# A change to a kernel

A Trainium2 kernel in Tile. Each change is traced through the code before it is run; then its result is given, and at the end why.

## The inputs

From the reference program:

~~~python
D_MODEL = 2048
BATCH = 1
SEQ = 512
DEPTH = 1
CTX_LEN = 256
GRID_W = 64
HEAD_DIM = 128
ATT_W = (3 * D_MODEL) // 4
N_Q_HEADS = ATT_W // HEAD_DIM
N_KV_HEADS = 4
Q_PER_KV = N_Q_HEADS // N_KV_HEADS
KV_W = N_KV_HEADS * HEAD_DIM
FNET_W = D_MODEL // 4
N_FNET_GROUPS = 4
FNET_GROUP = FNET_W // N_FNET_GROUPS
ROPE_THETA = 10000.0
ROPE_AXIS_DIM = HEAD_DIM // 2
ROPE_NFREQ = ROPE_AXIS_DIM // 2
Q_BLOCK = 128
EPS = 1e-6
OFF_Q = 0
OFF_K = OFF_Q + ATT_W
OFF_V = OFF_K + KV_W
OFF_ZA = OFF_V + KV_W
OFF_UB = OFF_ZA + ATT_W
OFF_ZB = OFF_UB + FNET_W
OFF_GA = OFF_ZB + FNET_W
OFF_GB = OFF_GA + D_MODEL
IN_W = OFF_GB + D_MODEL
R_ZA = 0
R_UB = OFF_UB - OFF_ZA
R_ZB = OFF_ZB - OFF_ZA
R_GA = OFF_GA - OFF_ZA
R_GB = OFF_GB - OFF_ZA
kernel_name = "hybrid_gqa_fnet_gated_dit_block"
_drawn_inputs = setup_inputs
def setup_inputs(seed: int = 0) -> dict:
    key = jax.random.key(seed)
    ks = jax.random.split(key, 16)
    f32 = jnp.float32
    nrm = lambda k, shape, s: jax.random.normal(k, shape, f32) * s
    return {
        "x": nrm(ks[0], (BATCH, SEQ, D_MODEL), 1.0),
        "c": nrm(ks[1], (BATCH, D_MODEL), 1.0),
        "ctx": nrm(ks[2], (BATCH, CTX_LEN, D_MODEL), 1.0),
        "c_ctx": nrm(ks[3], (D_MODEL,), 1.0),
        "w_ada": nrm(ks[4], (DEPTH, D_MODEL, 3 * D_MODEL), D_MODEL ** -0.5),
        "b_ada": nrm(ks[5], (DEPTH, 3 * D_MODEL), 0.01),
        "norm_g": 1.0 + nrm(ks[6], (DEPTH, D_MODEL), 0.01),
        "w_in": nrm(ks[7], (DEPTH, D_MODEL, IN_W), D_MODEL ** -0.5),
        "q_norm_g": 1.0 + nrm(ks[8], (DEPTH, HEAD_DIM), 0.01),
        "k_norm_g": 1.0 + nrm(ks[9], (DEPTH, HEAD_DIM), 0.01),
        "w_proj_a": nrm(ks[10], (DEPTH, ATT_W, D_MODEL), ATT_W ** -0.5),
        "w_proj_b": nrm(ks[11], (DEPTH, FNET_W, D_MODEL), FNET_W ** -0.5),
        "w_out": nrm(ks[12], (DEPTH, D_MODEL, D_MODEL), D_MODEL ** -0.5),
        "final_g": 1.0 + nrm(ks[13], (D_MODEL,), 0.01),
    }
def setup_inputs(seed=0):
    import zlib
    import numpy as np
    out = dict(_drawn_inputs(seed))
    spreads = {}
    factors = {'ctx': 5.043,
     'b_ada': 8.0,
     'norm_g': 8.0,
     'q_norm_g': 8.0,
     'k_norm_g': 8.0,
     'final_g': 5.567}
    for name, (base, spread) in spreads.items():
        noise = np.random.default_rng([zlib.crc32(name.encode()), seed]).standard_normal(out[name].shape)
        drawn = base * np.exp(spread * noise) if base else spread * noise
        out[name] = __import__('jax').numpy.asarray(drawn.astype(out[name].dtype))
    for name, factor in factors.items():
        out[name] = (out[name] * factor).astype(out[name].dtype)
    return out
~~~

## The kernel

This version passes the check below. Parts that the changes do not touch are left out, as marked.

~~~python
from contextlib import ExitStack
import numpy as np
import concourse.bass as bass
import concourse.tile as tile
from concourse import mybir
from concourse._compat import with_exitstack
from concourse.masks import make_identity
F32 = mybir.dt.float32
F32R = mybir.dt.float32r
ACT = mybir.ActivationFunctionType
ALU = mybir.AluOpType
AX = mybir.AxisListType
PSUM = bass.MemoryType.PSUM
DRAM = bass.MemoryType.DRAM
P = 128
D = 2048
T = 512
C = 256
KK = D // P
HD = 128
NH = 12
NKV = 4
GQ = NH // NKV
NKEY = T + C
KT = NKEY // P
EPS = 1e-6
GRID = 64
THETA = 10000.0
O_Q, O_K, O_V, O_ZA, O_UB, O_ZB, O_GA, O_GB, IN_W = 0, 1536, 2048, 2560, 4096, 4608, 5120, 7168, 9216
# ... lines 30 to 36 stand in the diff
CHAIN = ((0, 0), (0, 1), (1, 1), (1, 0))
# ... lines 38 to 46 stand in the diff
    for kb, nk in GROUPS:
        per = 8 // nk
        new = [(kb, nk, t, min(per, NS - t)) for t in range(0, NS, per)]
        new += [(kb + i, min(2, nk), -1, 4) for i in range(0, nk, 2)]
        for p in new:
            cols = p[1] * p[3] * P
            r.append((off, cols) + p)
            off += cols * P
    return r
@with_exitstack
def block_kernel(ctx, tc, xT, ctxT, x, c_row, w_ss, w_gate, vecs, qkg, rope, dft_c, dft_s,
                 w_start, w_kv, w_m, w_g, w_pab, w_o, final_g, out):
    nc = tc.nc
    sb = lambda name, bufs=1, side="left": ctx.enter_context(tc.tile_pool(name=name, bufs=bufs, side=side))
    def region(name, side="left", **kw):
        st = ExitStack()
        return st, st.enter_context(tc.tile_pool(name=name, bufs=1, side=side, **kw))
    const = sb("const")
    hm = sb("hm", KK)
    wp = sb("wp")
# ... lines 67 to 69 left out
    dsc = ctx.enter_context(tc.tile_pool(name="dsc", bufs=1, space=DRAM))
    gs = dsc.tile([KK, P], F32, name="gs")
    b_d = dsc.tile([2, P, 2, T], F32, name="b_d")
    at_d = dsc.tile([NH // 2, P, 2, T], F32, name="at_d")
    f_d = dsc.tile([4, P, 8, 256], F32, name="f_d")
    g_d = dsc.tile([2, 2, 4, P, 1024], F32, name="g_d")
    pss, ps = region("ps", None, space=PSUM)
    cnt = [0]
    def uid(s):
        cnt[0] += 1
        return f"{s}{cnt[0]}"
    def bank(shape=(P, 512)):
        return ps.tile(list(shape), F32, tag="b1", bufs=4, name=uid("pb"))
    def bank2():
        return ps.tile([P, 1024], F32, tag="b2", bufs=2, name=uid("pd"))
    def split_from(src, hi, lo):
        nc.scalar.activation(hi, src, ACT.Copy)
        nc.vector.tensor_tensor(lo, src, hi.bitcast(F32), op=ALU.subtract)
# ... lines 88 to 90 left out
    class Piece:
        def __init__(self, key, src, cols, n, kind="wp", ch=None, stage=0, pc=0, nxt=None, more=(), dst=None):
            self.key, self.src, self.cols, self.n, self.kind = key, src, cols, n, kind
            self.ch, self.stage, self.pc, self.nxt, self.more, self.dst = ch, stage, pc, nxt, more, dst
            self.raw, self.others, self.out = None, [], None
            self.slots = (ch is None) + (0 if ADD_BY_DMA else len(more) + (ch is not None and stage > 0))
    def stream(*a, **k):
        todo.append(Piece(*a, **k))
    def raw_tile():
        return wp.tile([P, 1024], F32, tag="raw", bufs=RAW, name=uid("wr"))
    def add_part(t, src):
        nc.gpsimd.dma_start(t, src, accum_op=ALU.add)
    def start_load():
        e = todo[0]
        if sum(a.slots for a in ahead) + e.slots > RAW:
            return False
        if e.ch is not None and e.stage == 0 and (e.ch not in left or left[e.ch][e.pc]):
            return False
        todo.pop(0)
        parts = list(e.more)
        if e.ch is None:
            e.raw = raw_tile()[:, : e.cols]
            nc.sync.dma_start(e.raw, e.src)
        elif e.stage == 0:
            nc.sync.dma_start(chain[e.ch][e.pc], e.src)
            left[e.ch][e.pc] = 1
        elif not ADD_BY_DMA:
            parts = [e.src]
        for m in parts:
            if ADD_BY_DMA:
                add_part(e.raw, m)
            else:
                e.others.append(raw_tile())
                nc.sync.dma_start(e.others[-1], m)
        ahead.append(e)
# ... lines 126 to 130 left out
    def hl_tiles():
        nhl[0] += 1
        pool = hl[0] if hl and nhl[0] % 4 < 2 else wp
        return [pool.tile([P, 1024], F32R, tag=t, bufs=HL, name=uid("w" + t)) for t in ("hi", "lo")]
    def split_piece(e):
        if e.out is not None or e.kind == "raw":
            return
        src = e.raw if e.ch is None else chain[e.ch][e.pc]
        for m in e.others:
            nc.vector.tensor_tensor(src, src, m, op=ALU.add)
        hi, lo = e.dst() if e.dst else hl_tiles()
        hi, lo = hi[:, : e.cols], lo[:, : e.cols]
        split_from(src, hi, lo)
        if e.ch is not None:
            if e.nxt is None:
                left[e.ch][e.pc] = 0
            elif ADD_BY_DMA:
                add_part(src, e.nxt)
        r = lambda t: t.rearrange("p (n m) -> p n m", n=e.n)
        e.out = (r(hi), r(lo))
    def get(key):
        load_more()
        assert ahead[0].key == key, (ahead[0].key, key)
        for e in ahead[: HL * (1 + len(hl))]:
            split_piece(e)
        load_more()
        e = ahead.pop(0)
        return e.raw if e.kind == "raw" else e.out
    def mm3(o, ah, al, bh, bl, start, stop, cont=False):
        nc.tensor.matmul(o, ah, bh, start=start, stop=False, skip_group_check=cont)
        nc.tensor.matmul(o, ah, bl, start=False, stop=False, skip_group_check=cont)
        nc.tensor.matmul(o, al, bh, start=False, stop=stop, skip_group_check=cont)
# ... lines 163 to 174 left out
    nc.vector.tensor_scalar(bsc1, bada[:, KK : 2 * KK], 1.0, None, op0=ALU.add)
# ... lines 176 to 178 left out
    hhi = [None] * KK
    hlo = [None] * KK
    for p in start_pieces():
        stream(("start", p), w_start[p[0] : p[0] + P * p[1]].rearrange("(p c) -> p c", p=P), p[1], p[2 + 1])
    for q in range(2):
        stream(("dfts", q), dft_s[:, q], 1024, 2, "raw")
    stream(("dftc", 0), dft_c, 256, 1, "raw")
    for w, half in ((0, 0), (0, 1), (1, 1)):
        for pc in range(8):
            stream(("kv", w, half, pc), w_kv[w, pc], 1024, 2)
    def stream_m(i):
        for h in range(2):
            stream(("m", i, h), w_m[i, h], 1024, 8)
    stream_m(10)
    fills = []
    for h in range(NH):
        if h + 2 < NH:
            fills.append(h)
        if h + 1 < NH:
# ... lines 198 to 203 stand in the diff
            key = (name, g, pc)
            if isinstance(what, tuple):
                p = [w[a, b, pc] for a, b in what]
                stream(key, p[0], 1024, 2, more=p[1:])
            elif what == 0 and not begin:
                stream(key, w[0, 0, pc], 1024, 2)
            else:
# ... lines 211 to 234 stand in the diff
    part = ppool.tile([P, NS - 2, T], F32, name="part")
    vals = ppool.tile([P, 4, T], F32, name="vals")
    pt = lambda i: part[:, i, :] if i < NS - 2 else q01[:, i - NS + 2, :]
    pa, pap = region("pa", "right")
    xt = pap.tile([P, KK, T], F32, name="xt")
    def wada_load(kb, h):
        w = pap.tile([P, 8, 256], F32, tag="wada", bufs=4, name=uid("wa"))
        nc.sync.dma_start(w, w_ss[kb, :, 8 * h : 8 * h + 8, :])
        return w
    for a, n in XCH:
# ... lines 245 to 251 left out
    nc.vector.tensor_scalar(ce, ce, 1.0, None, op0=ALU.add)
    nc.vector.reciprocal(ce, ce)
    nc.vector.tensor_tensor(c2[:, :, 0:2].rearrange("p k j -> p j k"),
                            cvt.rearrange("p (j k) -> p j k", j=2),
                            ce.rearrange("p (j k) -> p j k", j=2), op=ALU.mult)
    def squares(srcs, n, r, new, run=None):
        acc = bank2()
        for q in range(0, KK, 2):
            a, b = new(), new()
            for t, src in zip((a, b), srcs(q)):
                nc.scalar.activation(t, src, ACT.Square)
            nc.vector.tensor_tensor(a, a, b, op=ALU.add)
            if run is None:
                nc.tensor.matmul(acc[:, :n], ones, a, start=q == 0, stop=q == KK - 2)
            elif q == 0:
                nc.vector.tensor_copy(run, a)
            else:
                nc.vector.tensor_tensor(run, run, a, op=ALU.add)
        if run is not None:
            nc.tensor.matmul(acc[:, :n], ones, run, start=True, stop=True)
# ... lines 272 to 274 left out
    while todo and len(ahead) < RAW - 1:
        start_load()
    def make_h(hi, lo, src, rr, kb, j, pool, n):
        tmp = pool.tile([P, n], F32, tag="htmp", bufs=2, name=uid("ht"))
        nc.vector.scalar_tensor_tensor(tmp, src, gain[:, kb, j : j + 1], rr, op0=ALU.mult, op1=ALU.mult)
        nc.scalar.activation(hi, tmp, ACT.Identity, bias=shift[:, kb, j : j + 1])
        nc.vector.scalar_tensor_tensor(lo, tmp, shift[:, kb, j : j + 1], hi.bitcast(F32),
                                       op0=ALU.add, op1=ALU.subtract)
    def matvec(acc, pieces):
        kk = 0
        for w in pieces:
            for k in range(w.shape[1]):
# ... lines 287 to 290 left out
    def columns(acc):
# ... lines 292 to 297 left out
        nc.vector.tensor_reduce(r, sp.rearrange("p (h g r) -> p h r g", h=2, g=4)[:, :, 0:2, :], axis=AX.X, op=ALU.add)
        return r
    def start_work():
        ends = {kb + nk for kb, nk in GROUPS}
        begins = {kb for kb, nk in GROUPS}
        def keep(dst, acc, first):
            if first:
                nc.scalar.copy(dst, acc)
            else:
                nc.vector.tensor_tensor(dst, acc, dst, op=ALU.add)
        vacc = None
        for p in start_pieces():
            kb, nk, t, nt = p[2:]
            wh, wl = get(("start", p))
            if t >= 0:
                for i in range(nt):
                    acc = bank()
                    c = slice(P * i, P * i + P)
                    for k in range(nk):
                        mm3(acc, wh[:, k, c], wl[:, k, c], hhi[kb + k], hlo[kb + k], k == 0, k == nk - 1)
# ... lines 318 to 331 left out
        acc = bank2()
        matvec(acc, [wada.pop((kb, h), None) or wada_load(kb, h) for h in range(2)])
# ... lines 334 to 341 left out
    done = 0
    for kb in range(KK):
        if kb:
            modulation(kb)
        if kb % 2 == 0:
            pair = [hm.tile([P, 2, T], F32R, tag="h", name=uid(n)) for n in ("hh", "hl")]
        hhi[kb], hlo[kb] = (t[:, kb % 2, :] for t in pair)
# ... lines 349 to 355 left out
    for _ in work:
# ... lines 357 to 363 left out
        nc.vector.tensor_tensor(dst, z, e, op=ALU.mult)
# ... lines 365 to 384 left out
    raw = get(("dftc", 0))
# ... lines 386 to 388 left out
    AH = {}
    def channels(g):
        ah = fnp.tile([P, 4, 256], F32R, tag="ah", bufs=2, name=uid("ah"))
        al = fnp.tile([P, 4, 256], F32R, tag="al", bufs=2, name=uid("al"))
# ... lines 393 to 400 left out
    def positions(g):
        ah, al = AH.pop(g)
        acc = bank()
# ... lines 404 to 414 left out
    crs, crp = region("cr", "right")
# ... lines 416 to 431 left out
    squares(ct_load, C, rc, lambda: crp.tile([P, C], F32, tag="sq", bufs=4, name=uid("sq")),
            crp.tile([P, C], F32, name="run"))
# ... lines 434 to 460 left out
    def head_rstd(src, pool):
        sq = pool.tile([P, 4, HD], F32, tag="sq", bufs=1, name=uid("sq"))
        nc.scalar.activation(sq, src, ACT.Square)
        ss = pool.tile([P, 4], F32, tag="ss", bufs=2, name=uid("ss"))
        nc.vector.tensor_reduce(ss, sq, axis=AX.X, op=ALU.add)
# ... lines 466 to 468 left out
    def key_rows(acc, t):
        rr = head_rstd(acc, krp)
        kn = krp.tile([P, 4, HD], F32, tag="kn", bufs=1, name=uid("kn"))
        if t < 4:
            cosb = ropek[:, 0, t, None, :].broadcast_to([P, 4, HD])
            nc.vector.tensor_tensor(kn, acc, cosb, op=ALU.mult)
            t2 = krp.tile([P, 4, HD], F32, tag="sq", bufs=1, name=uid("t2"))
            r5 = lambda v: v.rearrange("p h (a f j) -> p h a f j", a=2, f=2)
            for f in range(2):
                sinb = ropek[:, 1, t, None, :].broadcast_to([P, 4, HD])
                nc.vector.tensor_tensor(r5(t2)[:, :, :, f, :], r5(acc)[:, :, :, 1 - f, :],
                                        r5(sinb)[:, :, :, f, :], op=ALU.mult)
            nc.vector.tensor_tensor(kn, kn, t2, op=ALU.add)
        else:
            nc.vector.tensor_tensor(kn, acc, gt[:, None, 0, :].broadcast_to([P, 4, HD]), op=ALU.mult)
        nc.vector.tensor_tensor(kn, kn, rr[:, :, None].broadcast_to([P, 4, HD]), op=ALU.mult)
        return kn
    def key_turn(kn, t):
        s = slice(t * P, (t + 1) * P)
        tp = bank()
# ... lines 489 to 492 left out
    for which, half in ((0, 0), (0, 1), (1, 1)):
        toks = range(3 * half, 3 * half + 3) if which == 0 else (4, 5)
        b = bank2()
        accs = [b[:, :512], b[:, 512:], bank()]
        for pc in range(8):
            wh, wl = get(("kv", which, half, pc))
            if half == 0:
                context_rows(2 * pc)
            for k in range(2):
                kk = 2 * pc + k
                for a, t in zip(accs, toks):
                    s = slice(t * P, (t + 1) * P) if t < 4 else slice((t - 4) * P, (t - 3) * P)
                    xh, xl = (hhi[kk][:, s], hlo[kk][:, s]) if t < 4 else (hch[:, kk, s], hcl[:, kk, s])
                    mm3(a, xh, xl, wh[:, k, :], wl[:, k, :], kk == 0, kk == KK - 1)
            if keys and pc in (1, 3, 5):
                a, t = keys.pop(0)
# ... lines 509 to 511 left out
        for a, t in zip(accs, toks):
            a = a.rearrange("p (h d) -> p h d", h=4)
            s = slice(t * P, (t + 1) * P)
            if which == 1:
                split_from(a, kvh[:, :, 1, s], kvl[:, :, 1, s])
            else:
                keys.append((a, t))
        if keys:
            kn = key_rows(*keys[0])
    kr.close()
    cp.close()
    ats_, atp = region("atp")
    ropeq = atp.tile([P, 2, 4, HD], F32, name="ropeq")
    gq = atp.tile([P, 2, HD], F32, tag="sq", bufs=1, name="gq")
    nc.scalar.dma_start(ropeq, rope)
    nc.scalar.dma_start(gq, qkg[:, 0:2, :])
    for a in range(2):
        nc.vector.scalar_tensor_tensor(ropeq[:, a], ropeq[:, a], HD ** -0.5,
                                       gq[:, None, a, :].broadcast_to([P, 4, HD]), op0=ALU.mult, op1=ALU.mult)
    later = []
    qs, zs = {}, {}
    def q_first(h, qe):
        tp = bank()
# ... lines 535 to 539 left out
        nc.vector.tensor_tensor(qn, v, ropeq[:, 0], op=ALU.mult)
        t2 = atp.tile([P, 4, HD], F32, tag="sq", bufs=1, name=uid("t2"))
        r4 = lambda w: w.rearrange("p t (a f j) -> p (t a) f j", a=2, f=2)
        nc.vector.tensor_tensor(r4(t2), r4(v)[:, :, ::-1, :], r4(ropeq[:, 1]), op=ALU.mult)
        nc.vector.tensor_tensor(qn, qn, t2, op=ALU.add)
        nc.vector.tensor_tensor(qn, qn, rr[:, :, None].broadcast_to([P, 4, HD]), op=ALU.mult)
        later.append([14, lambda: q_second(h, qn)])
    def q_second(h, qn):
        tq = bank()
        for t in range(4):
            nc.tensor.transpose(tq[:, t * P : (t + 1) * P], qn[:, t, :], ident)
        qh = atp.tile([P, T], F32R, tag="qh", bufs=2, name=uid("qh"))
        ql = atp.tile([P, T], F32R, tag="ql", bufs=2, name=uid("ql"))
        split_from(tq, qh, ql)
        qs[h] = qh, ql
    def q_done(h, acc):
        qe = atp.tile([P, T], F32, tag="qn", bufs=1, name=uid("qe"))
        nc.scalar.copy(qe, acc)
        later.append([4, lambda: q_first(h, qe)])
    def z_done(h, acc):
# ... lines 560 to 565 stand in the diff
            yield from mtile(i, acc)
            if i < 10:
# ... lines 568 to 573 stand in the diff
            next(fl, None)
            for e in later:
                e[0] -= 1
            while later and later[0][0] <= 0:
                later.pop(0)[1]()
    q_first(0, q01[:, 0, :])
    acc = bank()
    for n, _ in enumerate(mtile(10, acc)):
        pass
    z_done(0, acc)
    fill(4)
    later.pop(0)[1]()
    q_first(1, q01[:, 1, :])
    fill(4)
    later.pop(0)[1]()
    def form_row(j):
        hs = []
        for kb in (j, j + 8):
            t = atp.tile([P, T], F32, tag="hs", bufs=2, name=uid("hs"))
            nc.vector.tensor_tensor(t, hhi[kb].bitcast(F32), hlo[kb].bitcast(F32), op=ALU.add)
            hs.append(t)
        a11, a21, a12, a22 = hs[0][:, :256], hs[0][:, 256:], hs[1][:, :256], hs[1][:, 256:]
        f = atp.tile([P, 4, 256], F32, tag="f4", bufs=1, name=uid("f4"))
        nc.vector.tensor_tensor(f[:, 0, :], a21, a22, op=ALU.subtract)
        nc.vector.tensor_tensor(f[:, 2, :], a11, a21, op=ALU.subtract)
        nc.vector.tensor_tensor(f[:, 1, :], f[:, 2, :], a22, op=ALU.add)
        nc.vector.tensor_tensor(f[:, 3, :], a12, f[:, 1, :], op=ALU.subtract)
        nc.gpsimd.dma_start(f_d[:, :, j, :].rearrange("f p c -> p f c"), f)
    ats, probs, pts = {}, {}, {}
    NSTEP = 4 * NH
    def scores(i):
# ... lines 605 to 607 left out
        s = slice(t * P, (t + 1) * P)
        sc = bank2()
        for a, b in ((0, 512), (512, 768)):
            mm3(sc[:, a:b], qh[:, s], ql[:, s], kvh[:, g, 0, a:b], kvl[:, g, 0, a:b], True, True)
        mx = atp.tile([P, 4], F32, tag="mx", bufs=2, name=uid("mx"))
        nc.vector.tensor_reduce(mx[:, 0:1], sc[:, :NKEY], axis=AX.X, op=ALU.max, negate=True)
# ... lines 614 to 616 left out
        nc.vector.tensor_scalar(p, p, mx[:, 2:3], None, op0=ALU.mult)
        probs[i] = p
    def turn(i):
        p = probs.pop(i)
# ... lines 621 to 627 left out
        c = slice((i % 2) * P, (i % 2) * P + P)
        split_from(tp[:, :NKEY].rearrange("p (k q) -> p k q", k=KT), a[:, :, c], b[:, :, c])
    def values(half):
        h = half // 2
        g = h // GQ
        pth, ptl = pts.pop(half)
        av = bank()
        for k in range(KT):
            s = slice(k * P, (k + 1) * P)
            mm3(av[:, :256], kvh[:, g, 1, s], kvl[:, g, 1, s], pth[:, k, :], ptl[:, k, :], k == 0, k == KT - 1)
        if half % 2 == 0:
            ats[h] = atp.tile([P, T], F32, tag="at", bufs=2, name=uid("at"))
        c = slice(256 * (half % 2), 256 * (half % 2) + 256)
        nc.vector.tensor_tensor(ats[h][:, c], av[:, :256], zs[h][:, c], op=ALU.mult)
        if half % 2 == 1:
            nc.gpsimd.dma_start(at_d[h // 2, :, h % 2, :], ats[h])
# ... lines 644 to 646 left out
        fill(4)
        if i % 2 == 1 and i >= 3:
            values((i - 3) // 2)
        if 1 <= i <= NSTEP:
            turn(i - 1)
        if i % 5 == 4 and i // 5 < 8:
            form_row(i // 5)
        fill(4 - i % 2)
    fill(64)
# ... lines 656 to 665 stand in the diff
        return pool.tile([P] + list(shape), dt, tag="h" if pool is hm else "f", bufs=KK, name=uid("s"))
    def begin_chain(i, pool, srcs=None):
        chain[i] = [pool.tile([P, 1024], F32, name=f"R{i}{pc}") for pc in range(4)]
        left[i] = [0] * 4
        for pc in range(4 if srcs is not None else 0):
            nc.sync.dma_start(chain[i][pc], srcs[CHAIN[0][0], CHAIN[0][1], pc])
            left[i][pc] = 1
            if ADD_BY_DMA:
                add_part(chain[i][pc], srcs[CHAIN[1][0], CHAIN[1][1], pc])
# ... lines 675 to 761 stand in the diff
    gs_, gp = region("gp", "right", reuse_waits="tile")
    gparts = gp.tile([P, 2 * KK], F32, name="gparts")
    crow = [None]
    def gate_piece(q):
        if q % KK == 0:
            row = gp.tile([P, 1024], F32, tag="crow", bufs=1, name=uid("cr"))
            half = q // KK
            nc.gpsimd.dma_start(row, c_row[:, 1024 * half : 1024 * half + 1024].broadcast_to([P, 1024]))
            e = gp.tile([P, 1024], F32, tag="ga", bufs=2, name=uid("sg"))
            nc.scalar.activation(e, row, ACT.Sigmoid)
            nc.vector.tensor_tensor(row, row, e, op=ALU.mult)
            crow[0] = row
        w = get(("gate", q))
        nc.vector.scalar_tensor_tensor(w, w, 1.0, crow[0], op0=ALU.mult, op1=ALU.mult, accum_out=gparts[:, q : q + 1])
        if q == 2 * KK - 1:
            nc.vector.tensor_tensor(gcol, gparts[:, :KK], gparts[:, KK:], op=ALU.add)
            nc.vector.tensor_tensor(gcol, gcol, bada[:, 2 * KK :], op=ALU.add)
# ... lines 779 to 785 stand in the diff
        tp = pair(tag)
        for b in range(2):
            for t in range(4):
                c = slice((2 * i + b) * P, (2 * i + b + 1) * P)
                nc.tensor.transpose(tp[:, b, t * P : (t + 1) * P], merged[j, t // 2][:, t % 2, c], ident)
        if i == 0:
            raws[j] = [slot(pool, (4, 256)) for _ in range(2)]
        for h in range(2):
            nc.scalar.copy(raws[j][h][:, 2 * i : 2 * i + 2, :], tp[:, :, 256 * h : 256 * h + 256])
    def form(name, h):
        (a11, a21), (a12, a22) = raws[h], raws.get(h + 2, (None, None))
        if name in ("Z5", "S2"):
            comb[name, h] = slot(hm, (4, 256))
        if name == "Z5":
            nc.vector.tensor_tensor(comb[name, h], a21, a22, op=ALU.subtract)
            nc.vector.tensor_tensor(a21, a11, a21, op=ALU.subtract)
        elif name == "S2":
            nc.vector.tensor_tensor(comb[name, h], a21, a22, op=ALU.add)
# ... lines 804 to 810 stand in the diff
            accs = [pair("x" if which else "y") for _ in range(2)]
            if not which:
                ga = [load_gate(0, h, j) for h in range(2)]
            for pc in pcs:
# ... lines 815 to 822 stand in the diff
                    for k in range(2):
                        mm3(accs[t // 2][:, t % 2, :], sh[:, k, s], sl[:, k, s], wh[:, k, :], wl[:, k, :],
                            pc == pcs[0] and k == 0, pc == pcs[-1] and k == 1)
                if not which:
                    job()
            for h in range(2):
                if which:
                    nc.vector.tensor_tensor(gb[h], accs[h], gb[h], op=ALU.mult)
                else:
                    nc.vector.tensor_tensor(ga[h], accs[h], ga[h], op=ALU.mult)
                    nc.vector.tensor_tensor(gb[h], ga[h], gb[h], op=ALU.add)
                    merged[j, h] = gb[h]
        for i in range(2):
            jobs.append(lambda j=j, i=i, n=n: turn_merged(j, i, *(("y", fm) if n == 3 else ("x", hm))))
        if n == 1:
            jobs += [lambda m=m: form(m, 0) for m in ("A11", "A12", "Z5")]
# ... lines 839 to 855 stand in the diff
        for i in range(2):
            squares_of(t[:, i, :], 2 * half + i, j)
        nc.vector.tensor_tensor(t, t, row(fgs, j), op=ALU.mult)
    def out_done(g, half, c, v, t):
        j = 2 * g + c
# ... lines 861 to 873 stand in the diff
        nc.scalar.activation(r[:, 1:2], r[:, 0:1], ACT.Sqrt, bias=eps_t[:, 0:1], scale=1.0 / D)
        nc.vector.reciprocal(r[:, 1:2], r[:, 1:2])
        return r[:, 1:2]
    def store(t, j, q=None):
        (q or nc.sync).dma_start(out[t * P : (t + 1) * P, 512 * j : 512 * j + 512], o[t // 2, j][:, t % 2, :])
    def scale_early(t):
        r = rms(t)
        for j in range(4):
# ... lines 882 to 915 stand in the diff
    groups[1].run("P2")
    groups[0].run("Q5")
    groups[1].run("Q5")
    jobs += [lambda: form("S3", 0), lambda: form("S3", 1)]
    groups[0].run("Q6")
    groups[1].run("Q6")
    jobs += [lambda: form("S4", 0), lambda: form("S4", 1)]
    groups[0].run("P7")
    groups[1].run("P7")
    jobs += [lambda: form("A22", 0), lambda: form("A22", 1)]
    groups[0].run("Q3")
    groups[1].run("Q3")
# ... lines 928 to 935 stand in the diff
    groups[1].run("Q4")
    while jobs:
        job()
    opst.close()
def _constants():
    pos = np.arange(T)
    inv = (THETA ** (-np.arange(32, dtype=np.float64) / 32)).astype(np.float32)
    ang = np.stack([(pos // GRID).astype(np.float32)[:, None] * inv,
                    (pos % GRID).astype(np.float32)[:, None] * inv], axis=1)
# ... lines 945 to 955 left out
def _layout(x, c, ctx, c_ctx, w_ada, b_ada, norm_g, w_in, q_norm_g, k_norm_g, w_proj_a, w_proj_b, w_out, final_g):
    A = lambda v: np.ascontiguousarray(v)
    x, ctx, w_ada, w_in = (np.asarray(v)[0] for v in (x, ctx, w_ada, w_in))
    w_pa, w_pb, w_o = (np.asarray(v)[0] for v in (w_proj_a, w_proj_b, w_out))
# ... lines 960 to 963 left out
    d["ctxT"] = A(ctx.T.reshape(KK, P, C).transpose(1, 0, 2))
    wk = w_ada.reshape(KK, P, 3, KK, P)
    d["w_ss"] = A(wk[:, :, :2].transpose(3, 1, 0, 2, 4).reshape(KK, P, KK, 2 * P))
    d["w_gate"] = A(w_ada[:, 2 * D :].reshape(2, 1024, KK, P).transpose(0, 2, 3, 1).reshape(2 * KK, P, 1024))
# ... lines 968 to 974 left out
    d["qkg"] = A(np.broadcast_to(rows[None], (P, 4, HD)))
# ... lines 976 to 978 left out
    d["w_start"] = A(np.concatenate(
        [(cols(kb, nk, O_V, 512) if t < 0 else np.concatenate([cols(kb, nk, o, P) for o in START[t : t + nt]], axis=2)).reshape(-1)
         for _, _, kb, nk, t, nt in start_pieces()]))
# ... lines 982 to 986 left out
    def chunks(w):
        w = w.reshape(8, 2, P, -1, 512).transpose(3, 0, 2, 1, 4)
        return w.reshape(w.shape[0], 8, P, 1024)
# ... lines 990 to 992 left out
    d["w_o"] = blocks(w_o)
    d["x"] = A(x.reshape(2, 2, P, 4, 512).transpose(0, 3, 2, 1, 4))
    d["final_g"] = A(np.asarray(final_g)[None])
    return d
def kernel(**inputs):
    import concourse.bacc as bacc
    from concourse.bass_utils import run_bass_kernel_spmd
    arrays = _layout(**inputs)
    nc = bacc.Bacc("TRN2", target_bir_lowering=False, num_devices=1, dynamic_dma_scratch_size=8192)
    aps = {k: nc.dram_tensor(f"in_{k}", v.shape, mybir.dt.from_np(v.dtype), kind="ExternalInput").ap()
# ... lines 1003 to 1008 left out
~~~

## The check

Each version is built for the chip and then run in the instruction-level simulator with its race detector on. The run must end, and the outputs must be finite and agree with the reference within bounds. A version can fail by a data race, a semaphore race, a deadlock, NaN or inf, wrong values, a read of memory that it has not written, or a refusal by the build. The simulator fills memory that was never written with NaN and refuses most reads of bytes that still belong to an earlier tile. Tile gives a tile its slot at its first write; tiles of one tag take their slots in the order in which the code first writes them, while other ready work may be reordered; a deadlock over slots is found when the kernel is built.

## Change 1, to the kernel above

~~~diff
--- before.py
+++ after.py
@@ -30,7 +30,7 @@
 START = [O_UB + P * i for i in range(4)] + [O_ZB + P * i for i in range(4)] + [O_Q, O_Q + P]
 NS = len(START)
 GROUPS = [(0, 1), (1, 1), (2, 2), (4, 4), (8, 4), (12, 4)]
-RAW = 4
+RAW = 5
 HL = 2
 ADD_BY_DMA = True
 FORMS = ("Z5", "S2", "S3", "S4")
@@ -38,9 +38,15 @@
 PRODUCTS = (("P1", "A11", 0, "a"), ("Q5", "Z5", 1, "b"), ("P2", "A12", ((1, 0),), "a"), ("Q6", "S2", 2, "b"),
             ("P7", "S3", ((0, 1), (1, 1)), "c"), ("Q3", "S4", ((1, 1),), "b"), ("Q4", "A22", 3, "c"))
 ONE_GROUP = ("P1", "Q5", "P2", "Q6", "P7", "Q3", "Q4")
+FIRST_GROUP = ("P1", "P2", "P7", "Q5", "Q6", "Q3", "Q4")
 TWO_GROUPS = ("P1", "P2", "Q5", "Q6", "P7", "Q3", "Q4")
 CHUNKS = (0, 2, 1, 3)
 BRANCH_A, BRANCH_B = (0, 1, 2, 3, 4, 5), (6, 7)
+def n_gates(piece):
+    return 0 if piece < 4 else 2 if piece % 6 == 2 else 1
+def between(g, name, pc):
+    f = {"P2": "S3", "P7": "Z5", "Q5": "S2", "Q6": "S4"}.get(name)
+    return [("form", f, pc - 1)] if f and g == 0 and pc in (1, 2) else []
 XCH = [(0, 4), (4, 4), (8, 4), (12, 2), (14, 2)]
 def start_pieces():
     off, r = 0, []
@@ -198,6 +204,7 @@
             fills.append(11 + h)
     for i in fills:
         stream_m(i)
+    tiles = lambda: [slot(fm, (1024,), F32R) for _ in range(2)]
     def stream_product(name, g, w, ch, begin=True):
         what = next(p[2] for p in PRODUCTS if p[0] == name)
         for pc in range(4):
@@ -211,24 +218,31 @@
                 src = w[CHAIN[what][0], CHAIN[what][1], pc]
                 nxt = w[CHAIN[what + 1][0], CHAIN[what + 1][1], pc] if what < 3 else None
                 stream(key, src, 1024, 2, ch=ch, stage=what, pc=pc, nxt=nxt)
+            for f in between(g, name, pc):
+                stream(f, f_d[FORMS.index(f[1]), :, 4 * f[2] : 4 * f[2] + 4, :].rearrange("p j c -> p (j c)"), 1024, 4,
+                       dst=tiles)
     for g in range(4):
-        for name in ONE_GROUP:
+        for name in FIRST_GROUP if g == 0 else ONE_GROUP:
             stream_product(name, g, w_g[g], 0, g > 0)
     S = {}
-    def source(i):
-        src = b_d[i - 6] if i >= 6 else at_d[i]
-        stream(("src", i), src.rearrange("p n m -> p (n m)"), 1024, 2, dst=lambda: [slot(fm, (1024,), F32R) for _ in range(2)])
-    nq = 0
+    nq = piece = 0
     for n, j in enumerate(CHUNKS):
         for pc in BRANCH_B + BRANCH_A:
             if n == 0:
-                source(pc)
+                src = b_d[pc - 6] if pc >= 6 else at_d[pc]
+                stream(("src", pc), src.rearrange("p n m -> p (n m)"), 1024, 2, dst=tiles)
             stream(("pab", j, pc), w_pab[j, pc], 1024, 2)
-            stream(("gate", nq), w_gate[nq], 1024, 1, "raw")
-            nq += 1
+            for _ in range(n_gates(piece)):
+                stream(("gate", nq), w_gate[nq], 1024, 1, "raw")
+                nq += 1
+            piece += 1
+    parts_of_x = {("P2", 0): [(0, 0)], ("P2", 1): [(0, 2)], ("P7", 0): [(1, 1)], ("P7", 1): [(1, 3)],
+                  ("Q3", 0): [(0, 1)], ("Q3", 1): [(0, 3)], ("Q4", 0): [(1, 0), (1, 2)]}
     for name in TWO_GROUPS:
         for g in range(2):
             stream_product(name, 4 + g, w_o[g], g, g == 0)
+            for half, j in parts_of_x.get((name, g), ()):
+                stream(("x", half, j), x[half, j].rearrange("p t c -> p (t c)"), 1024, 1, "raw")
     bbst, bbpool = region("bb", "right")
     bb = bbpool.tile([P, 4, T], F32, name="bb")
     pst, ppool = region("part", "right")
@@ -560,6 +574,92 @@
         z = atp.tile([P, T], F32, tag="z", bufs=2, name=uid("z"))
         silu_into(z, acc, atp)
         zs[h] = z
+    def pair(tag):
+        return ps2.tile([P, 2, 512], F32, tag=tag, bufs=2, name=uid(tag))
+    forms = {"A11": [(hhi[j][:, :256], hlo[j][:, :256]) for j in range(8)],
+             "A12": [(hhi[j + 8][:, :256], hlo[j + 8][:, :256]) for j in range(8)],
+             "A22": [(hhi[j + 8][:, 256:], hlo[j + 8][:, 256:]) for j in range(8)]}
+    jobs = []
+    def job():
+        if jobs:
+            jobs.pop(0)()
+    class Group:
+        def __init__(self, g, forms, new, done, tags, last=None):
+            self.g, self.forms, self.new, self.done, self.tags, self.last = g, forms, new, done, tags, last
+            self.acc, self.V = {}, None
+        def mm(self, a, form, j, t, w, start, stop, cont=False):
+            s = slice(t * P, (t + 1) * P)
+            ah, al = self.forms[form][j]
+            mm3(a[t] if isinstance(a, list) else a[:, t, :], ah[:, s], al[:, s], w[0][:, j % 2, :], w[1][:, j % 2, :],
+                start, stop, cont)
+        def steps(self, name, a):
+            form = next(f for n, f, _, c in PRODUCTS if n == name)
+            for pc in range(4):
+                w = get((name, self.g, pc))
+                for k in range(2):
+                    for t in range(2):
+                        self.mm(a, form, 2 * pc + k, t, w, pc == 0 and k == 0, pc == 3 and k == 1)
+                        yield
+        def run(self, name):
+            form, which = next((f, c) for n, f, _, c in PRODUCTS if n == name)
+            alone = isinstance(self.acc.get(which), list)
+            start = alone or which not in self.acc
+            if start:
+                self.acc[which] = pair(self.tags[which])
+            a = self.acc[which]
+            if name == "Q4" and self.last:
+                return self.finish(a, form)
+            for pc in range(4):
+                w = get((name, self.g, pc))
+                for k in range(2):
+                    for t in range(2):
+                        self.mm(a, form, 2 * pc + k, t, w, start and pc == 0 and k == 0,
+                                pc == 3 and k == 1, cont=not start)
+                for key in between(self.g, name, pc):
+                    self.forms[key[1]][4 * key[2] : 4 * key[2] + 4] = rows4(*get(key))
+                job()
+            sub = lambda o, x, y: nc.vector.tensor_tensor(o, x, y, op=ALU.subtract)
+            if name == "P1":
+                self.X = self.new()
+                nc.scalar.copy(self.X, a)
+            elif name == "Q5":
+                self.Y = self.new()
+                nc.scalar.copy(self.Y, a)
+            elif name == "P2":
+                t = None
+                if alone:
+                    t = self.new()
+                    nc.vector.tensor_tensor(t, a, self.X, op=ALU.add)
+                self.done(0, 0, t if alone else a, t)
+            elif name == "Q6":
+                self.V = self.new()
+                sub(self.V, a, self.X)
+                sub(self.Y, self.V, self.Y)
+            if name in ("P7", "Q6") and self.V is not None and "c" in self.acc:
+                sub(self.V, self.V, self.acc["c"])
+                self.done(1, 1, self.V, self.V)
+            if name == "Q3":
+                sub(self.X, a, self.X)
+                self.done(0, 1, self.X, self.X)
+            elif name == "Q4":
+                sub(self.Y, a, self.Y)
+                self.done(1, 0, self.Y, self.Y)
+        def finish(self, a, form):
+            w = []
+            for t in range(2):
+                for j in range(8):
+                    if len(w) <= j // 2:
+                        w.append(get(("Q4", self.g, j // 2)))
+                        job()
+                        job()
+                    self.mm(a, form, j, t, w[j // 2], False, j == 7, cont=True)
+                self.last(self.Y, a, t)
+    def gate_done(half, c, v, t):
+        t = new_ev() if t is None else t
+        g = group.g
+        nc.scalar.activation(t, v, ACT.Sigmoid)
+        nc.scalar.dma_start(g_d[g // 2, half, 2 * (g % 2) + c], t.rearrange("p t c -> p (t c)"))
+    first = Group(0, forms, lambda: new_ev(), gate_done, {"a": "x", "b": "y", "c": "x"})
     def filler():
         for i in fills:
             acc = bank()
@@ -568,6 +668,8 @@
                 q_done(i + 2, acc)
             else:
                 z_done(i - 10, acc)
+        first.acc["a"] = [bank() for _ in range(2)]
+        yield from first.steps("P1", first.acc["a"])
     fl = filler()
     def fill(n):
         for _ in range(n):
@@ -656,10 +758,6 @@
     ats_.close()
     kvs.close()
     bst.close()
-    pss.close()
-    ps2 = ctx.enter_context(tc.tile_pool(name="ps2", bufs=1, space=PSUM, reuse_waits="tile"))
-    def pair(tag):
-        return ps2.tile([P, 2, 512], F32, tag=tag, bufs=2, name=uid(tag))
     fm = ctx.enter_context(tc.tile_pool(name="fm", bufs=1, reuse_waits="tile"))
     rp = ctx.enter_context(tc.tile_pool(name="rp", bufs=1, reuse_waits="tile"))
     def slot(pool, shape, dt=F32):
@@ -675,87 +773,22 @@
     begin_chain(0, rp, w_g[0])
     evs, evp = region("evp", "right", reuse_waits="tile")
     hl.append(evp)
+    new_ev = lambda: evp.tile([P, 2, 512], F32, tag="ev", bufs=4, name=uid("ev"))
     rows4 = lambda hi, lo: [(hi[:, j, :], lo[:, j, :]) for j in range(4)]
     def split_form(src, pool):
         hi, lo = slot(pool, (4, 256), F32R), slot(pool, (4, 256), F32R)
         split_from(src, hi, lo)
         return rows4(hi, lo)
-    forms = {"A11": [(hhi[j][:, :256], hlo[j][:, :256]) for j in range(8)],
-             "A12": [(hhi[j + 8][:, :256], hlo[j + 8][:, :256]) for j in range(8)],
-             "A22": [(hhi[j + 8][:, 256:], hlo[j + 8][:, 256:]) for j in range(8)]}
-    new_ev = lambda: evp.tile([P, 2, 512], F32, tag="ev", bufs=4, name=uid("ev"))
-    for i, name in enumerate(FORMS):
-        forms[name] = []
-        for h in range(2):
-            raw = new_ev().rearrange("p t c -> p (t c)")
-            nc.scalar.dma_start(raw, f_d[i, :, 4 * h : 4 * h + 4, :].rearrange("p j c -> p (j c)"))
-            forms[name] += split_form(raw.rearrange("p (j c) -> p j c", j=4), fm)
-    jobs = []
-    def job():
-        if jobs:
-            jobs.pop(0)()
-    class Group:
-        def __init__(self, g, forms, new, done, tags, last=None):
-            self.g, self.forms, self.new, self.done, self.tags, self.last = g, forms, new, done, tags, last
-            self.acc = {}
-        def mm(self, a, form, j, t, w, start, stop, c=slice(0, 512), cont=False):
-            s = slice(t * P, (t + 1) * P)
-            ah, al = self.forms[form][j]
-            mm3(a[:, t, c], ah[:, s], al[:, s], w[0][:, j % 2, c], w[1][:, j % 2, c], start, stop, cont)
-        def run(self, name):
-            form, which = next((f, c) for n, f, _, c in PRODUCTS if n == name)
-            start = which not in self.acc
-            if start:
-                self.acc[which] = pair(self.tags[which])
-            a = self.acc[which]
-            if name == "Q4" and self.last:
-                return self.finish(a, form)
-            for pc in range(4):
-                w = get((name, self.g, pc))
-                for k in range(2):
-                    for t in range(2):
-                        self.mm(a, form, 2 * pc + k, t, w, start and pc == 0 and k == 0,
-                                pc == 3 and k == 1, cont=not start)
-                job()
-            sub = lambda o, x, y: nc.vector.tensor_tensor(o, x, y, op=ALU.subtract)
-            if name == "P1":
-                self.X = self.new()
-                nc.scalar.copy(self.X, a)
-            elif name == "Q5":
-                self.Y = self.new()
-                nc.scalar.copy(self.Y, a)
-            elif name == "P2":
-                self.done(0, 0, a, None)
-            elif name == "Q6":
-                self.V = self.new()
-                sub(self.V, a, self.X)
-                sub(self.Y, self.V, self.Y)
-            elif name == "P7":
-                sub(self.V, self.V, a)
-                self.done(1, 1, self.V, self.V)
-            elif name == "Q3":
-                sub(self.X, a, self.X)
-                self.done(0, 1, self.X, self.X)
-            else:
-                sub(self.Y, a, self.Y)
-                self.done(1, 0, self.Y, self.Y)
-        def finish(self, a, form):
-            w = []
-            for t, lo, hi in ((0, 0, 512), (1, 0, 256), (1, 256, 512)):
-                for j in range(8):
-                    if len(w) <= j // 2:
-                        w.append(get(("Q4", self.g, j // 2)))
-                        job()
-                        job()
-                    self.mm(a, form, j, t, w[j // 2], False, j == 7, slice(lo, hi), cont=True)
-                self.last(self.Y, a, t, lo, hi)
+    for f in FORMS:
+        forms[f] = [None] * 8
+    first.X = new_ev()
+    for t in range(2):
+        nc.scalar.copy(first.X[:, t, :], first.acc["a"][t])
+    pss.close()
+    ps2 = ctx.enter_context(tc.tile_pool(name="ps2", bufs=1, space=PSUM, reuse_waits="tile"))
     for g in range(4):
-        def gate_done(half, c, v, t, g=g):
-            t = new_ev() if t is None else t
-            nc.scalar.activation(t, v, ACT.Sigmoid)
-            nc.scalar.dma_start(g_d[g // 2, half, 2 * (g % 2) + c], t.rearrange("p t c -> p (t c)"))
-        group = Group(g, forms, new_ev, gate_done, {"a": "x", "b": "y", "c": "x"})
-        for name in ONE_GROUP:
+        group = first if g == 0 else Group(g, forms, new_ev, gate_done, {"a": "x", "b": "y", "c": "x"})
+        for name in FIRST_GROUP[1:] if g == 0 else ONE_GROUP:
             group.run(name)
     hl.pop()
     evs.close()
@@ -779,7 +812,7 @@
             nc.gpsimd.dma_start(gs.rearrange("k p -> p k"), gcol)
     def load_gate(which, half, j):
         t = gp.tile([P, 2, 512], F32, tag="gb" if which else "ga", bufs=4 if which else 2, name=uid("g"))
-        nc.scalar.dma_start(t, g_d[which, half, j].rearrange("p (t c) -> p t c", t=2))
+        nc.gpsimd.dma_start(t, g_d[which, half, j].rearrange("p (t c) -> p t c", t=2))
         return t
     raws, merged, mf, comb = {}, {}, {n: [None] * 8 for n in ("A11", "A12", "A22") + FORMS}, {}
     def turn_merged(j, i, tag, pool):
@@ -804,7 +837,7 @@
             nc.vector.tensor_tensor(a12, a12, comb[name, h], op=ALU.subtract)
         src = {"A11": a11, "A12": a12, "A22": a22, "S3": a21, "S4": a12}.get(name)
         mf[name][4 * h : 4 * h + 4] = split_form(comb[name, h] if src is None else src, hm)
-    nq = 0
+    nq = piece = 0
     for n, j in enumerate(CHUNKS):
         gb = [load_gate(1, h, j) for h in range(2)]
         for pcs, which in ((BRANCH_B, 1), (BRANCH_A, 0)):
@@ -815,8 +848,10 @@
                 if n == 0:
                     S[pc] = get(("src", pc))
                 wh, wl = get(("pab", j, pc))
-                gate_piece(nq)
-                nq += 1
+                for _ in range(n_gates(piece)):
+                    gate_piece(nq)
+                    nq += 1
+                piece += 1
                 sh, sl = S[pc]
                 for t in range(4):
                     s = slice(t * P, (t + 1) * P)
@@ -839,17 +874,18 @@
         elif n == 2:
             jobs.append(lambda: form("A11", 1))
     o, gates, fgs = {}, [], []
-    for g in range(2):
-        for l, src in ((gates, gs.rearrange("(o k) p -> o (k p)", o=1)), (fgs, final_g)):
-            t = slot(fm, (2, 512))
-            nc.scalar.dma_start(t, src[:, 1024 * g : 1024 * g + 1024].broadcast_to([P, 1024]))
-            l.append(t)
+    def load_rows():
+        for g in range(2):
+            for l, src in ((gates, gs.rearrange("(o k) p -> o (k p)", o=1)), (fgs, final_g)):
+                t = slot(fm, (2, 512))
+                nc.scalar.dma_start(t, src[:, 1024 * g : 1024 * g + 1024].broadcast_to([P, 1024]))
+                l.append(t)
     row = lambda l, j: l[j // 2][:, j % 2, None, :].broadcast_to([P, 2, 512])
     ssq = const.tile([P, 4, 5], F32, name="ssq")
     nc.vector.memset(ssq, 0.0)
     new_o = lambda: slot(fm, (2, 512))
     def squares_of(v, t, i):
-        tmp = wp.tile([P, 1024], F32, tag="raw", bufs=RAW, name=uid("sq"))[:, : v.shape[-1]]
+        tmp = slot(fm, (1024,))[:, : v.shape[-1]]
         nc.scalar.activation(tmp, v, ACT.Square, accum_out=ssq[:, t, i : i + 1])
     def finish_chunk(half, j):
         t = o[half, j]
@@ -861,13 +897,10 @@
         t = new_o() if t is None else t
         nc.vector.tensor_tensor(t, v, row(gates, j), op=ALU.mult)
         o[half, j] = t
-        if ADD_BY_DMA:
-            nc.gpsimd.dma_start(t, x[half, j], accum_op=ALU.add)
-        else:
-            xs = slot(fm, (2, 512))
-            nc.gpsimd.dma_start(xs, x[half, j])
-            nc.vector.tensor_tensor(t, t, xs, op=ALU.add)
-        jobs.extend([lambda: None] * 2 + [lambda: finish_chunk(half, j)])
+        nc.vector.tensor_tensor(t, t, get_x(half, j), op=ALU.add)
+        jobs.extend([lambda: finish_chunk(half, j)])
+    def get_x(half, j):
+        return get(("x", half, j)).rearrange("p (t c) -> p t c", t=2)
     def rms(t):
         r = const.tile([P, 2], F32, tag="r", bufs=4, name=uid("r"))
         nc.vector.tensor_reduce(r[:, 0:1], ssq[:, t, :], axis=AX.X, op=ALU.add)
@@ -882,34 +915,33 @@
             v = o[t // 2, j][:, t % 2, :]
             nc.scalar.mul(v, v, r)
             store(t, j)
-    def last(Y, a, t, lo, hi):
+    def last(Y, a, t):
         while jobs:
             job()
-        j, tok = 2, 2 + t
-        v = Y[:, t, lo:hi]
-        tmp = wp.tile([P, 1024], F32, tag="raw", bufs=RAW, name=uid("lt"))[:, : hi - lo]
-        nc.vector.tensor_tensor(tmp, a[:, t, lo:hi], gates[1][:, 0, lo:hi], op=ALU.mult)
-        nc.vector.tensor_tensor(v, tmp, v, op=ALU.add)
-        squares_of(v, tok, j if lo == 0 else 4)
-        if hi == 512:
-            r = rms(tok)
-            part = lambda i: o[1, i][:, t, :]
-            nc.vector.tensor_scalar(part(0), part(0), r, None, op0=ALU.mult)
-            store(tok, 0)
-            nc.scalar.mul(part(3), part(3), r)
-            nc.vector.tensor_scalar(part(1), part(1), r, None, op0=ALU.mult)
-            store(tok, 1)
-            store(tok, 3, nc.scalar)
-            nc.vector.scalar_tensor_tensor(part(2), part(2), r, fgs[1][:, 0, :], op0=ALU.mult, op1=ALU.mult)
-            store(tok, 2)
+        tok = 2 + t
+        tmp = slot(fm, (2, 512))[:, 0, :]
+        for lo, i in ((0, 2), (256, 4)):
+            c = slice(lo, lo + 256)
+            nc.vector.tensor_tensor(tmp[:, c], a[:, t, c], gates[1][:, 0, c], op=ALU.mult)
+            nc.vector.tensor_tensor(Y[:, t, c], tmp[:, c], Y[:, t, c], op=ALU.add)
+            squares_of(Y[:, t, c], tok, i)
+        r = rms(tok)
+        part = lambda i: o[1, i][:, t, :]
+        nc.vector.tensor_scalar(part(0), part(0), r, None, op0=ALU.mult)
+        store(tok, 0)
+        nc.scalar.mul(part(3), part(3), r)
+        nc.vector.tensor_scalar(part(1), part(1), r, None, op0=ALU.mult)
+        store(tok, 1)
+        store(tok, 3, nc.scalar)
+        nc.vector.scalar_tensor_tensor(part(2), part(2), r, fgs[1][:, 0, :], op0=ALU.mult, op1=ALU.mult)
+        store(tok, 2)
     groups = [Group(4 + g, mf, new_o, lambda *a, g=g: out_done(g, *a), {"a": "x", "b": "y", "c": "x"},
                     last if g else None) for g in range(2)]
     groups[0].run("P1")
     gs_.close()
     opst, op = region("op", "right", reuse_waits="tile")
-    begin_chain(1, op, w_o[1])
     hl.append(op)
-    jobs += [lambda: form("A12", 1), lambda: form("Z5", 1)]
+    jobs += [load_rows, lambda: begin_chain(1, op, w_o[1]), lambda: form("A12", 1), lambda: form("Z5", 1)]
     groups[1].run("P1")
     jobs += [lambda: form("S2", 0), lambda: form("S2", 1)]
     groups[0].run("P2")
@@ -928,8 +960,7 @@
     jobs += [lambda: None, lambda: scale_early(0), lambda: scale_early(1)]
     Y = groups[1].Y
     groups[0].run("Q4")
-    xs = slot(fm, (2, 512))
-    nc.gpsimd.dma_start(xs, x[1, 2])
+    xs = get_x(1, 2)
     nc.vector.tensor_tensor(Y, Y, row(gates, 2), op=ALU.mult)
     nc.vector.tensor_tensor(Y, xs, Y, op=ALU.subtract)
     o[1, 2] = Y
~~~

### Trace

1. Hunks in order.
- `RAW` 4 → 5: one more 4 KiB `raw` slot in `wp`.
- `FIRST_GROUP`, `n_gates`, `between`: new orders.
- Streaming: `form` pieces with `dst=tiles` (pool `fm`); gate pieces counted by `n_gates`; `x` pieces as raw.
- `pair`, `forms`, `Group` and `gate_done` move earlier; `first` runs P1 inside `filler` on two `b1` banks.
- `ps2` opens after the copies of `first.acc["a"]`; the four forms are filled lazily.
- `load_gate` moves to the gpsimd queue.
- Merge loop: `gate_piece` is called `n_gates(piece)` times.
- `load_rows` and `begin_chain(1, ...)` become jobs; `squares_of` and `last` use `slot(fm, ...)`; x comes through `get_x`.

2. P1 in the filler. The stream after `stream_m(i)` begins with g = 0's P1, with `begin` false, so these are plain 1024-column loads. `first.steps("P1", ...)` gets ("P1", 0, 0..3) in that order, and `between(0, "P1", pc)` is empty. The accumulators are two `bank()` tiles of tag `b1` with 4 slots, leaving two for the others. They are copied into `first.X` before `pss.close()`. Closed by that copy.

3. Could a form load be traced before `form_row` writes `f_d`? Five slots ahead, ("form", "S3", 0) can be issued at P1's third piece (P1 2, P1 3, P2 0, P2 1, form). `mtile` is left out; 16 yields per tile, one per kk, fits the head pace (two tiles per head against 30 fills in four steps). Then 21 × 16 = 336 yields come before P1, plus 8 before its third piece, less the 8 fills before the loop: 336. At 7.5 per trip that is near i = 44, while the last `form_row(7)` is at i = 39. On that inference it closes.

4. First group, order P1, P2, P7, Q5, Q6, Q3, Q4. Chain stages are 1 (Q5), 2 (Q6), 3 (Q4), still rising. S3 arrives during P2 for P7, Z5 during P7 for Q5, S2 during Q5 for Q6, S4 during Q6 for Q3. For P2, `alone` is true, so a new pair starts and `t = a + X`. At P7 `self.V is not None` is false, so nothing is done; at Q6 V is set and "c" is present, so `done(1, 1, ...)` runs once. In the other groups Q6 finds no "c" and P7 finishes. The values agree.

5. Form slots: 4 forms × 2 halves × hi/lo = 16 tiles of tag `f` against `bufs=KK` = 16. `tiles` is called only when a form or a `src` piece is in the split window; in the last P1 get that window is two entries, P1 3 and P2 0, so `fm` exists by the first call. Closed.

6. Gate counts. `piece < 4` gives 0; of pieces 4..31, pieces 8, 14, 20, 26 give 2 and the other 24 give 1: 8 + 24 = 32 = 2·KK. Both loops use the same order, so the key assertion holds. Numbering: pieces 4–7 carry q 0–3; 8: 4, 5; 9–13: 6–10; 14: 11, 12; 15: 13; 16: 14; 17: 15; 18: 16; 19: 17; 20: 18, 19; 21: 20; 22: 21; 23: 22.

7. What does `gate_piece` need at q = 0 and q = 16? It takes `e = gp.tile([P, 1024], F32, tag="ga", bufs=2, ...)`, then `row = row * e`. `load_gate(0, h, j)` uses the same tag with 2 slots, and `ga = [load_gate(0, h, j) for h in range(2)]` runs before the branch-A piece loop. Each chunk is two B pieces, then six A pieces. Previously one gate per piece put q = 0 and q = 16 at pieces 0 and 16, both first B pieces, before that chunk's `ga` tiles. Now they are at pieces 4 and 18, both inside branch A, with both `ga` slots taken. `e` is therefore the third tile and must wait for a `ga` release. That release comes after `tensor_tensor(gb[h], ga[h], gb[h])`, which needs `accs[h]` complete over all six A pieces.

8. Does chunk n = 0 survive this? Until `e` exists, each gate's raw tile stays held, since its `scalar_tensor_tensor` reads `crow[0]`. Raw order from piece 4: src, pab, g0; src, pab, g1; src, pab, g2; src, pab, g3. Before piece 7's src and pab the held gates are g0, g1, g2: three of five slots. The two left serve src and pab, which free on their split. Branch A finishes, `ga` is released, `e` is written and the gates drain. No cycle here.

9. Chunk n = 2 is pieces 16–23, with A being 18–23. q = 16 at piece 18 makes a new `row` and `e`; `e` waits for this chunk's `ga`. Raw first writes in order: pab18, g16, pab19, g17, pab20, g18, g19, pab21, g20, pab22, g21, pab23.
- After piece 20: g16, g17, g18, g19 held, one slot free.
- pab21 uses the fifth slot, is split and frees it; g20 takes it. All five slots now hold gates.
- pab22 needs a slot.

10. Can any of those gates free itself? Each waits on `crow[0]` = `row` after the multiply by `e`. `e` waits for a `ga` slot. `ga` waits for `accs`, whose last matmuls (`pc == pcs[-1]`) use pab22 and pab23. pab22 waits for a raw slot held by a gate. The circle is complete: raw → crow → `e` → `ga` → accs → pab22 → raw. Reordering ready work does not help: tiles of one tag are first written in code order, so neither pab22 before g20 nor `e` before the two `ga` loads is possible. A different engine queue for the `ga` loads does not change it. `row` with `bufs=1` only waits for q = 15's use and is no escape.

11. Remaining places. The x order follows `parts_of_x`: P2 calls done(0, 0), giving (0, 0) and (0, 2); P7 gives (1, 1), (1, 3); Q3 gives (0, 1), (0, 3); Q4 of group 0 gives (1, 0), then `xs = get_x(1, 2)`. These match. Two `turn_merged` jobs remain after the last chunk and run in group 0's P1, so the four new jobs run at group 1's four P1 pieces, before P2 reads A12 or `gates`. Closed. The sum for the extra raw slot cannot be formed from the printed pools.

12. Weighing: the only certain fault is the slot cycle at pieces 18–23, which holds on every schedule and is met while the kernel is built, before any value is computed. A space refusal is possible but unsupported. The forecast is a deadlock over the `raw` and `ga` slots.

Verdict before the run: it deadlocks (chance of passing: 4 in 100).

### Result

The version deadlocked.

~~~text
DeadlockException: Deadlock detected!
Tile sg1539_9134 (needed by I-9135, InstActivation from kernel.py::804) is waiting for a slot of tag 'ga' of pool 'gp' (bufs=2); all of that tag's slots are held by g1535_9126, g1536_9128.
Tile wr1552_9227 (needed by I-9228, InstDMACopy from kernel.py::119) is waiting for a slot of tag 'raw' of pool 'wp' (bufs=5); all of that tag's slots are held by wr1526_9058, wr1530_9091, wr1540_9137, wr1546_9181, wr1551_9225.
If the tiles on a line above must be live at the same time, raise bufs= for their tag or give some of them another tag.
  line 1036, in kernel: with tile.TileContext(nc) as tc:
~~~

## Trying a fix

Steps 7 to 10 found it: `sg1539` is the `e` of q = 16, `g1535` and `g1536` the chunk's `ga` tiles, the five held raw tiles g16 to g20, and `wr1552` pab22. The double gate at piece 20 must come at piece 17.

~~~diff
--- before.py
+++ after.py
@@ -44,5 +44,5 @@
 BRANCH_A, BRANCH_B = (0, 1, 2, 3, 4, 5), (6, 7)
 def n_gates(piece):
-    return 0 if piece < 4 else 2 if piece % 6 == 2 else 1
+    return 0 if piece < 4 else 2 if piece in (8, 14, 17, 26) else 1
 def between(g, name, pc):
     f = {"P2": "S3", "P7": "Z5", "Q5": "S2", "Q6": "S4"}.get(name)
~~~

Piece 17 now takes q = 15 and 16, so `e` precedes chunk 2's `ga` loads and needs only chunk 1's release. The total stays 32, both loops agree, and no space is added. At q = 0 three gates are held before piece 7, leaving two slots for src and pab. The risk is a second fault hidden in the output products, where the 16 `f` slots are tight, or one in left-out lines. Chance of passing: 75 in 100.

The patched version passed the check.

The run confirms that the moved double gate cures the fault, with the count still 32; the patched version was not run on a chip. "must come at piece 17" is too strong: piece 16 also precedes the `ga` loads. "needs only chunk 1's release" holds for the slot, but `row` also waits for q = 15. Even gate spacing is given up. The q = 0 tile still shares `ga` inside branch A.

## Why change 1 failed

The rule, from the code and the message: a tile waits for a slot of its tag, and tiles of one tag are first written in code order. A tile may wait behind tiles that later loads must release, as at q = 0, only while enough load slots stay free for those loads. It deadlocks when buffers that wait for that tile's result hold every slot those loads need, as at q = 16. Before the change one gate went with each piece, so both sigmoid tiles came in branch B, ahead of that chunk's `load_gate(0, h, j)` calls.

On a chip. The build stops while the instructions are being ordered, so no program exists and nothing reaches a chip.

The trace in hindsight. Steps 7, 9 and 10 decided it. Step 10 has one slip: `pc == pcs[-1]` holds at piece 23 alone within that branch, so the last matmuls of `accs` use pab23, while pab22 feeds earlier matmuls of the same sums. The ring is unchanged, because `accs` needs both pieces.

Step 3 rested on a yield count for the left-out `mtile`, and step 5 on the contents of `hl` before `evp` is appended. The failing build does not settle step 3's count. The patched version differs only in which pieces carry two gates and passes, so in the simulator the `f_d` order, the form slots, the `x` order and the space for `RAW = 5` hold. It also bears out step 8: q = 0 still falls on piece 4, and the first chunk completes. The trace named no second fault.

To carry over. When a change moves the trip on which a tile is first written, check which tiles of the same tag are live on the new trip, and whether their release needs loads whose slots are held by work waiting for that tile.
